# A change to a kernel

A Trainium2 kernel in raw Bass. Each change is traced through the code before it is run; then its result is given, and at the end why.

## The inputs

From the reference program:

~~~python
D_MODEL = 1024
BATCH = 1
SEQ = 512
DEPTH = 1
GRID_W = 64
CTX_LEN = 256
HEAD_DIM = 64
NA_WIDTH = D_MODEL // 2
NA_HEADS = NA_WIDTH // HEAD_DIM
NA_WIN_ROWS = 8
NA_WIN_COLS = 16
LRU_WIDTH = D_MODEL - NA_WIDTH
LRU_BLOCKS = 8
LRU_BLOCK = LRU_WIDTH // LRU_BLOCKS
CONV_W = 4
CONV_LEFT = (CONV_W - 1) // 2
LRU_C = 8.0
MIX_WIDTH = NA_WIDTH + LRU_WIDTH
IN_COLS = 3 * NA_WIDTH + 2 * LRU_WIDTH
SPLITS = (NA_WIDTH, 2 * NA_WIDTH, 3 * NA_WIDTH, 3 * NA_WIDTH + LRU_WIDTH)
N_EXPERTS = 16
N_GROUPS = 4
EXPERTS_PER_GROUP = N_EXPERTS // N_GROUPS
TOP_K = 2
EXPERT_FF = D_MODEL // 2
N_MOD = 6
ATTN_SCALE = HEAD_DIM ** -0.5
EPS = 1e-6
NEG_INF = -1e30
kernel_name = "hybrid_natten_rglru_groupmoe_dit"
~~~

The reference program's inputs, by name, type and shape:

~~~text
x: float32 [1, 512, 1024]
c: float32 [1, 1024]
ctx: float32 [1, 256, 1024]
c_ctx: float32 [1024]
w_mod: float32 [1, 1024, 6144]
b_mod: float32 [1, 6144]
norm_mix: float32 [1, 1024]
norm_ffn: float32 [1, 1024]
w_in: float32 [1, 1024, 2560]
w_out: float32 [1, 1024, 1024]
q_gain: float32 [1, 64]
k_gain: float32 [1, 64]
na_bias: float32 [1, 8, 15, 31]
conv_w: float32 [1, 4, 512]
conv_b: float32 [1, 512]
lru_w_r: float32 [1, 2, 8, 64, 64]
lru_b_r: float32 [1, 2, 512]
lru_w_i: float32 [1, 2, 8, 64, 64]
lru_b_i: float32 [1, 2, 512]
lru_lambda: float32 [1, 2, 512]
router_w: float32 [1024, 16]
router_b: float32 [16]
exp_w1: float32 [1, 16, 1024, 512]
exp_w3: float32 [1, 16, 1024, 512]
exp_w2: float32 [1, 16, 512, 1024]
~~~

## The kernel

This version passes the check below. Parts that the changes do not touch are left out, as marked.

~~~python
import concourse.bass as bass
from concourse import mybir
from contextlib import ExitStack
F32 = mybir.dt.float32
F32R = mybir.dt.float32r
I32 = mybir.dt.int32
U32 = mybir.dt.uint32
ALU = mybir.AluOpType
ACT = mybir.ActivationFunctionType
AX = mybir.AxisListType
P = 128
D = 1024
KD = D // P
T = 512
C = 256
NT = T // P
NC = C // P
GW = 64
GR = T // GW
# ... lines 20 to 22 left out
KW = 16
# ... lines 24 to 26 left out
NE = 16
# ... lines 28 to 31 left out
QC = P // GR
KC = 2 * KW
KCOL0 = [0, QC - KW // 2, 2 * QC - KW // 2, GW - KC]
BROW = (GR - 1) * TC + QC + KC
PAD = 64
UL = 1 + C + 3 + T + 2
UO = UL - 3
XO = C + 3
R = 32
CB = P // R
# ... lines 42 to 48 stand in the diff
C_BMOD, C_NMIX, C_NFFN, C_CW, C_CB, C_BR, C_BI, C_LAM, C_C, C_CC, C_QG, C_KG, NCOL = (
    0, 48, 56, 64, 80, 84, 92, 100, 108, 116, 124, 125, 126)
def build(nc, x, c, ctx_in, c_ctx, w_mod, b_mod, norm_mix, norm_ffn, w_in, w_out, q_gain, k_gain, na_bias,
# ... lines 52 to 60 stand in the diff
    with ctx:
        def sb(name, shape, dt=F32):
            return ctx.enter_context(nc.sbuf_tensor(name, shape, dt))
        def sem(name):
            return ctx.enter_context(nc.semaphore(name))
        def placed(name, words, shape):
            tensor = sb(name, shape)
            return tensor, nc.sbuf_base - 4 * words
        ring, ring_at = placed("ring", NSLOT * CH, [P, NSLOT, CH])
        pre, pre_at = placed("pre", 22560, [P, 22560])
        hx, hx_at = placed("hx", 6144, [P, 6144])
        mix, mix_at = placed("mix", 2 * MW * T, [P, 2 * MW, T])
        gax = sb("gax", [P, D])
# ... lines 74 to 76 left out
        ones = sb("ones", [P, P])
# ... lines 78 to 84 left out
        small = sb("small", [P, 64])
# ... lines 86 to 102 left out
        rows = pre[0:NCOL, LT0:LT0 + P]
        hxT = hx[:, :].rearrange("p (k t) -> p k t", k=KD)
        x2 = hx[:, 0:4096].rearrange("p (j d) -> p j d", j=NT)
# ... lines 106 to 108 left out
        qsq = mixf[:, 0:2 * W].rearrange("p (b t) -> p b t", b=2)
        knat = mixf[:, 2 * W:4 * W].rearrange("p (b t) -> p b t", b=2)
        mod_row = pre[:, 6144:8192]
        row_sum = small[:, 32:34]
        ffn_row = small[:, 36:60].rearrange("p (z k) -> p z k", z=3)
        hsum = sb("hsum", [P, 2, 2, H])
        ytmp = pre[:, 15872:15872 + 512]
        sq_out = pre[:, 20480:20480 + D]
# ... lines 117 to 185 stand in the diff
        csem = [sem(f"expert_chunk{i}") for i in range(11)]
        def cols(w, n0, n=512):
            return w[:, n0:n0 + n].rearrange("(k p) n -> p k n", p=P)
        wm, wi, wo = w_mod[0], w_in[0], w_out[0]
        GB = (0, 1)
        YB = (2, 7)
        XB = ((0, 1), (3, 4), (0, 1), (3, 4))
        LB = (5, 5, 5, 6)
# ... lines 194 to 214 left out
        PW = 256
# ... lines 216 to 221 left out
        NH = len(homes)
# ... lines 223 to 230 left out
        H_, Y_ = B[2], B[5]
# ... lines 232 to 245 left out
        def _(sp):
            for r0, n, src in param_rows[5:]:
                sp.dma_start(pre[r0:r0 + n, LT0:LT0 + P], src).then_inc(rows_in, 16)
            for j in range(NT):
                sp.dma_start(xs[:, j, :], x[0, P * j:P * (j + 1), :]).then_inc(xsem[j], 16)
            for j in range(NC):
                sp.dma_start(xs[:, NT + j, :], ctx_in[0, P * j:P * (j + 1), :]).then_inc(xsem[NT + j], 16)
            def pieces(n0, n1):
                for n in range(n0, n1):
                    if n < 2:
                        sp.wait_ge(mod_ps, 4)
                    else:
                        sp.wait_ge(macc, n - 1)
                    sp.dma_start(piece(n), cols(wm, 2 * D + PW * n, PW)).then_inc(psem[n % 2], 16)
            for i, (name, src, s_, free) in enumerate(stream):
                if name == "q":
                    pieces(0, 8)
                if name == "o0":
                    pieces(8, 12)
                if free:
                    sp.wait_ge(*free)
                sp.dma_start(ring[:, s_, :].rearrange("p (k n) -> p k n", k=KD), src).then_inc(wsem[s_], 16)
# ... lines 268 to 274 stand in the diff
                                         "(p k) n -> p k n", p=P)).then_inc(csem[n % NH], 16)
# ... lines 276 to 281 stand in the diff
            fetch(1)
            sp.wait_ge(macc, NP)
            fetch(2)
            sp.wait_ge(sc_max, 2 * NPAIR)
            sp.wait_ge(sc_ps, 2 * NPAIR)
            fetch(3)
            fetch(4)
# ... lines 289 to 312 stand in the diff
            link_n = [0]
            def link(ins):
                link_n[0] += 1
                ins.then_inc(pch, 1)
                pool.wait_ge(pch, link_n[0])
            link(g.memset(ident[:], 0.0))
            g.affine_select(out=ident[:], in_=ident[:], compare_op=ALU.not_equal, fill=1.0, base=0,
                            pattern=[[-1, P]], channel_multiplier=1).then_inc(ident_s, 1)
            g.memset(ones[:], 1.0).then_inc(consts_ready, 1)
            g.memset(epsc[:], EPS).then_inc(consts_ready, 1)
# ... lines 323 to 332 stand in the diff
            pool.wait_ge(gw_z, 3)
            g.dma_start(gax[0:1, :], b_mod[0:1, 2 * D:3 * D]).then_inc(misc_in, 16)
            g.dma_start(gfx[0:1, :], b_mod[0:1, 5 * D:6 * D]).then_inc(misc_in, 16)
            _, landed, val = chunk("mod3")
            pool.wait_ge(landed, val)
            for d in range(2):
                for gi, w in enumerate((lru_w_r, lru_w_i)):
                    for q in range(2):
                        g.dma_start(pre[HD * q:HD * (q + 1), 13568:15616].rearrange(
                            "p (d g m n) -> p d g m n", d=2, g=2, m=MW)[:, d, gi, :, HD * q:HD * (q + 1)],
                            w[0, d].rearrange("(m q) k n -> q k m n", q=2)[q]).then_inc(gw_in, 16)
            tz = table.rearrange("(a b) -> a b", a=1)
            link(g.memset(l_h[0:1, 0:PAD], 0.0))
            g.dma_start(tz[:, 0:PAD], l_h[0:1, 0:PAD]).then_inc(tab_in, 16)
            g.dma_start(tz[:, PAD + H * TR * TC:2 * PAD + H * TR * TC], l_h[0:1, 0:PAD]).then_inc(tab_in, 16)
            g.dma_start(l_i[0:H, 0:TR * TC], na_bias[0].rearrange("h a b -> h (a b)")).then_inc(tab_z, 16)
            pool.wait_ge(tab_z, 16)
            link(g.tensor_copy(l_q[0:H, 0:TR * TC], l_i[0:H, 0:TR * TC][:, ::-1]))
            g.dma_start(tz[:, PAD:PAD + H * TR * TC].rearrange("a (h k) -> (a h) k", h=H),
                        l_q[0:H, 0:TR * TC]).then_inc(tab_in, 16)
# ... lines 353 to 365 left out
            for v, q0 in enumerate((0, QC, GW - QC)):
# ... lines 367 to 371 left out
                for h in range(H):
                    dst = bm[:, v, h, :].rearrange("p (j r) -> p r j", r=GR)
                    if v == 0:
                        link(g.affine_select(out=dst, in_=view(h, 0, KC), compare_op=ALU.is_ge, fill=NEG,
                                             base=GR * (KW // 2) + GR - 1, pattern=[[0, GR], [GR, KC]],
                                             channel_multiplier=-1))
# ... lines 378 to 380 left out
                    elif v == 1:
                        link(g.affine_select(out=dst, in_=view(h, 0, KC), compare_op=ALU.is_ge, fill=NEG,
                                             base=GR - 1, pattern=[[0, GR], [GR, KC]], channel_multiplier=-1))
                        link(g.affine_select(out=dst, in_=dst, compare_op=ALU.is_ge, fill=NEG,
                                             base=GR * (KW - 1), pattern=[[0, GR], [-GR, KC]],
                                             channel_multiplier=1))
                    else:
                        link(g.affine_select(out=dst, in_=view(h, 0, KC), compare_op=ALU.is_ge, fill=NEG,
                                             base=GR * (KW + KW // 2 - 1), pattern=[[0, GR], [-GR, KC]],
                                             channel_multiplier=1))
                        link(g.affine_select(out=dst[:, :, 0:KW], in_=dst[:, :, 0:KW], compare_op=ALU.is_ge,
                                             fill=NEG, base=-GR * (KW // 2) + GR - 1,
                                             pattern=[[0, GR], [GR, KW]], channel_multiplier=-1))
            g.nop().then_inc(bm_ready, 1)
            pool.wait_ge(v_ev, NT + NC)
            g.dma_start(V[0:HD, 6:9, :], V[HD:P, 0:3, :]).then_inc(vodd_in, 16)
            g.dma_start(V[HD:P, 6:9, :], V[0:HD, 1:4, :]).then_inc(vodd_in, 16)
            pool.wait_ge(v_ps, NT + NC)
# ... lines 399 to 483 stand in the diff
            for r0, n, src in param_rows[:5]:
                act.dma_start(pre[r0:r0 + n, LT0:LT0 + P], src).then_inc(rows_in, 16)
            for r0, src in ((C_QG, q_gain), (C_KG, k_gain)):
                for q in range(2):
                    act.dma_start(pre[r0:r0 + 1, LT0 + HD * q:LT0 + HD * (q + 1)], src).then_inc(rows_in, 16)
            act.wait_ge(cols_ready, 1)
            a.activation(cs[:].rearrange("p k s -> p s k"),
                         col[:, C_C:C_C + 16].rearrange("p (s k) -> p s k", s=2), ACT.Silu).then_inc(cs_ready, 1)
            act.wait_ge(lam_ready, 1)
            a.activation(lam[:, 1, :], lam[:, 0, :], ACT.Exp, scale=-1.0).then_inc(lam_ready, 1)
            for j in range(NT + NC):
                act.wait_ge(xsem[j], 16)
                a.activation(hx[:, D * j:D * (j + 1)], xs[:, j, :], ACT.Square, accum_out=small[:, j:j + 1]).then_inc(ssq_ready, 1)
            act.wait_ge(ssq_ready, NT + NC)
            act.wait_ge(consts_ready, 3)
            a.activation(small[:, 8:8 + NT + NC], small[:, 0:NT + NC], ACT.Sqrt, scale=1.0 / D,
                         bias=epsc[:]).then_inc(srt_ready, 1)
            def mod_rows(n):
                act.wait_ge(mod_ps, n + 1)
                a.activation(mod_row[:, 512 * n:512 * (n + 1)], B[6][:, :], ACT.Copy).then_inc(mod_ev, 1)
# ... lines 504 to 619 left out
            def router_rows(j, h, done):
# ... lines 621 to 623 left out
                a.activation(h2T[:, j % 2, 4 * h:4 * h + 4, :].rearrange("p k t -> p (k t)"), B[XB[j][h]][:, :],
                             ACT.Copy).then_inc(done, 1)
            square2(2)
            root2(2, 3)
            act.wait_ge(o_ps, NPAIR)
            router_rows(0, 0, h2_ev)
            router_rows(1, 0, h2_ev)
            act.wait_ge(h2_ev2, 2)
# ... lines 632 to 636 left out
            act.wait_ge(logit_in, NT + 1)
            a.activation(rt[:, 0:NT * NE], rt[:, 256:256 + NT * NE], ACT.Sigmoid).then_inc(aff_ready, 1)
            for j in (2, 3):
                act.wait_ge(roots_set, j)
                a.activation(xn[:, j, :].rearrange("p (q h m) -> p h q m", q=CB, h=2),
                             x2[:, j, :].rearrange("p (h q m) -> p h q m", q=CB, h=2), ACT.Copy,
                             scale=small[:, 24 + j:25 + j]).then_inc(xn2_ready, 1)
            a.activation(esil[:, 0:1], epsc[:], ACT.Silu).then_inc(sil_warm, 1)
# ... lines 645 to 703 stand in the diff
            link_n = [0]
            def link(ins):
# ... lines 706 to 713 stand in the diff
                v.memset(uraw[:, m, :], 0.0).then_inc(vz, 1)
# ... lines 715 to 725 stand in the diff
            link(v.tensor_scalar(half_b[:], col[:, C_BR:C_BR + 16], 0.5, None, ALU.mult))
            link(v.tensor_scalar(small[:, 30:31], col[:, C_QG:C_QG + 1], HD ** -0.5, None, ALU.mult))
            link(v.tensor_scalar(lam[:, 5, :], col[:, C_LAM:C_LAM + 8], -1.0, None, ALU.mult))
            v.tensor_tensor(lam[:, 0, :], lam[:, 5, :], col[:, C_LAM:C_LAM + 8], ALU.max).then_inc(lam_ready, 1)
            dve.wait_ge(lam_ready, 2)
            link(v.tensor_scalar(lam[:, 2, :], lam[:, 1, :], 2.0, None, ALU.add))
            link(v.reciprocal(lam[:, 2, :], lam[:, 2, :]))
            link(v.tensor_tensor(lam[:, 2, :], lam[:, 2, :], lam[:, 1, :], ALU.mult))
# ... lines 734 to 742 left out
            v.tensor_scalar(lam[:, 2, :], lam[:, 1, :], -4.0, None, ALU.mult).then_inc(lam_ready, 1)
            v.tensor_scalar(lam[:, 4, :], lam[:, 1, :], 2.0, None, ALU.mult).then_inc(lam_ready, 1)
            dve.wait_ge(srt_ready, 1)
# ... lines 746 to 753 left out
            for half in range(2):
                dve.wait_ge(rows2_ps, half + 1)
                part, aa = mod1[:, 8 * half:8 * half + 8, :], a1[:, 4 * half:4 * half + 4, :]
# ... lines 757 to 767 left out
            def mod_piece(n):
                src = piece(n)
# ... lines 770 to 774 left out
                if quarter in (0, 3):
                    dst = (gax if quarter == 0 else gfx)[:, PW * (n % 4):PW * (n % 4 + 1)]
                else:
                    dst = acct[:, PW * (n % 2):PW * (n % 2 + 1)]
# ... lines 779 to 810 left out
            def kq_evac(i):
                dve.wait_ge(kq_t, i + 1)
                j, dst, gain = (i, kT, col[:, C_KG:C_KG + 1]) if i < NT + NC else (i - NT - NC, qT, small[:, 30:31])
# ... lines 814 to 881 left out
            def broadcast_row(i):
                dst = (gax, gfx)[i // 2]
# ... lines 884 to 919 left out
            def out_rows(p):
# ... lines 921 to 992 left out
            wk = [rt[:, 1100 + 8 * n:1100 + 8 * n + 2 * NT].rearrange("p (k j) -> p k j", k=2) for n in range(4)]
# ... lines 994 to 1037 left out
            ins.then_inc(rank_m, 1)
            oh_both = rt[:, 2 * NTE:4 * NTE].rearrange("p (k j e) -> p k j e", k=2, j=NT)
            picked = rt[:, 5 * NTE:7 * NTE].rearrange("p (k j e) -> p k j e", k=2, j=NT)
            def both(a, w):
                return a.unsqueeze(1).to_broadcast([P, 2, NT, w])
# ... lines 1043 to 1047 left out
            dve.wait_ge(rank_ps, 1)
            link(v.tensor_scalar(ntile.rearrange("p (m g) -> p m g", g=NG),
                                 B[1][:, NTE:NTE + NE].rearrange("p (g m) -> p m g", g=NG), float(R + 1), R / 2 - 0.5,
                                 ALU.max, ALU.add))
            link(v.tensor_scalar(ntile, ntile, ROUND, None, ALU.add))
            link(v.tensor_scalar(ntile, ntile, -ROUND, 1.0 / R, ALU.add, ALU.mult))
            link(v.tensor_tensor_scan(upto, ones[:, 0:NE], ntile, 0.0, ALU.mult, ALU.add))
            link(v.tensor_tensor(basev.rearrange("p (g m) -> p m g", g=NG), upto.rearrange("p (m g) -> p m g", g=NG),
                                 ntile.rearrange("p (m g) -> p m g", g=NG), ALU.subtract))
            link(v.tensor_tensor(picked, oh_both, both(B[1][:, 0:NTE].rearrange("p (j e) -> p j e", j=NT), NE),
                                 ALU.mult))
# ... lines 1059 to 1084 stand in the diff
            link(v.tensor_scalar(half, half, -ROUND / R, -1.0, ALU.add, ALU.add))
            link(v.scalar_tensor_tensor(out=end, in0=half, scalar=4.0, in1=end, op0=ALU.mult, op1=ALU.subtract))
# ... lines 1087 to 1100 stand in the diff
                return ab2[:, z, :].unsqueeze(2).to_broadcast([P, KD, R])
            def blocks(ap):
# ... lines 1103 to 1112 stand in the diff
                if not isinstance(n, int) or n:
                    dve.wait_ge(h_ps, n)
                dve.wait_ge(xm_scaled, n + 1)
                v.tensor_tensor(blocks(hsT), blocks(xm), wide(1), ALU.add).then_inc(hs_ready, 1)
            def gated(n):
                dve.wait_ge(sil_ready, n + 1)
                if not isinstance(n, int) or n:
                    dve.wait_ge(t2_ev, n)
                v.tensor_tensor(eact, esil, H_[:, P:2 * P], ALU.mult).then_inc(act_ready, 1)
                if not isinstance(n, int) or n:
                    dve.wait_ge(yt_ps, n)
                dve.wait_ge(act_ready, n + 1)
# ... lines 1125 to 1137 stand in the diff
            take_rows(0, 1)
            dve.wait_ge(plan_in, 1)
            dve.wait_ge(gf_ev, 1)
            last = dve.value_load(plan[0:1, 3 * NE - 1:3 * NE], min_val=NE // 2 - 1, max_val=MAXT // 4 - 1)
            def tile_step(n):
                shift_rows(n + 1)
                gated(n)
            def take_ahead(h, i):
# ... lines 1146 to 1155 left out
            with dve.Fori(1, last) as h:
                for i in range(4):
                    tile_step(4 * h + i + 1)
                    scaled(h, i)
                    take_ahead(h, i)
            for i in range(2):
                tile_step(4 * last + i + 1)
                scaled(last, i)
                if i < 1:
                    take_ahead(last, i)
# ... lines 1166 to 1171 stand in the diff
            pe.wait_ge(rows_in, 16 * 14)
            pe.wait_ge(ident_s, 1)
            pe.wait_ge(bank_z, 2)
            te.transpose(B[7][:, 0:NCOL], rows, ident[0:NCOL, 0:NCOL]).then_inc(cols_ps, 1)
            def modulation(n):
                slot, s, val = chunk(f"mod{n}")
                pe.wait_ge(s, val)
                if n:
                    pe.wait_ge(mod_ev, n)
# ... lines 1181 to 1184 left out
                ins.then_inc(mod_ps, 1)
            pe.wait_ge(cols_ready, 1)
            pe.wait_ge(cs_ready, 1)
            modulation(0)
            pe.wait_ge(xn_ready, NT + NC)
            for k in range(KD):
                if k >= 3:
                    pe.wait_ge(tr_ev, k - 2)
# ... lines 1193 to 1280 left out
            def broadcast_row(i):
                src = (gax, gfx)[i // 2]
# ... lines 1283 to 1415 left out
            pe.wait_ge(ot_ev, NPAIR)
            logits(3)
            pe.wait_ge(macc, NP)
            pe.wait_ge(x2_ready, 2 * NT)
            for q in range(CB):
                ins = te.matmul(B[7][R * q:R * (q + 1), 0:QD], ones[:, 0:R], gfx[:, QD * q:QD * (q + 1)], start=True,
                                stop=True)
            ins.then_inc(gf_ps, 1)
            pe.wait_ge(rank_m, 1)
            te.matmul(B[1][:, 0:NT * NE], tri[:], sel_m, start=True, stop=False)
# ... lines 1426 to 1437 stand in the diff
                    pe.wait_ge(act_ready, n)
                for k in range(KD):
                    if first and k % 4 == 0:
                        pe.wait_ge(csem[(3 * e + k // 4) % NH], landed_at[3 * e + k // 4])
                    w = chunk13(e, k // 4)
                    for q in range(CB):
                        ins = te.matmul(H_[R * q:R * (q + 1), 0:2 * P].rearrange("p (w n) -> p w n", w=2),
                                        hsT[:, R * k:R * (k + 1)], w[:, k % 4, :, P * q:P * (q + 1)], start=(k == 0),
                                        stop=(k == KD - 1))
                    if k == KD // 2 - 1:
                        ins.then_inc(half_ps, 1)
                ins.then_inc(h_ps, 1)
            def rows_out(n1, e):
                pe.wait_ge(t2_ev, n1)
                pe.wait_ge(y_ev, n1)
                pe.wait_ge(csem[(3 * e + 2) % NH], landed_at[3 * e + 2])
# ... lines 1454 to 1461 left out
            for e in range(NE):
                tiles = pe.value_load(plan[0:1, e:e + 1], min_val=1, max_val=MAXT)
                base = pe.value_load(plan[0:1, NE + ORDER[e]:NE + ORDER[e] + 1], min_val=2, max_val=MAXT) if e else 0
# ... lines 1465 to 1491 left out
~~~

## The check

Each version is built for the chip and then run in the instruction-level simulator with its race detector on. The run must end, and the outputs must be finite and agree with the reference within bounds. A version can fail by a data race, a semaphore race, a deadlock, NaN or inf, wrong values, a read of memory that it has not written, or a refusal by the build. The simulator fills memory that was never written with NaN and refuses most reads of bytes that still belong to an earlier tile.

## Change 1, to the kernel above

~~~diff
--- before.py
+++ after.py
@@ -42,7 +42,6 @@
 QD = D // CB
 MAXT = 60
 ORDER = [EG * (i % NG) + i // NG for i in range(NE)]
-TRASH = T * CB
 ROUND = 1.5 * 2.0 ** 28
 NSLOT = 4
 CH = 4096
@@ -52,9 +51,8 @@
           conv_w, conv_b, lru_w_r, lru_b_r, lru_w_i, lru_b_i, lru_lambda, router_w, router_b,
           exp_w1, exp_w3, exp_w2, out):
     table = nc.dram_tensor("bias_table_padded", (2 * PAD + H * TR * TC,), F32, kind="Internal").ap()
-    xn_dram = nc.dram_tensor("xn_quarters", (TRASH, QD), F32, kind="Internal").ap()
-    out_rows = out[0].rearrange("t (q n) -> (t q) n", q=CB)
-    xn_cols = xn_dram.rearrange("(r c q) n -> c r (q n)", c=GW, q=CB)
+    slot_rows = nc.dram_tensor("slot_rows", (MAXT * R, D), F32, kind="Internal").ap()
+    residual_rows = nc.dram_tensor("residual_rows", (NT, P, D), F32, kind="Internal").ap()
     x_cols = x[0].rearrange("(r c) d -> c r d", c=GW)
     out_cols = out[0].rearrange("(r c) d -> c r d", c=GW)
     ctx = ExitStack()
@@ -117,69 +115,51 @@
         xn = pre[:, 0:4096].rearrange("p (b d) -> p b d", b=NT)
         h2T = pre[:, 13312:15360].rearrange("p (b k t) -> p b k t", b=2, k=KD)
         rt = pre[:, 12288:14336]
-        xg = [pre[:, 20480:20736], hx[:, 4608:4864], hx[:, 5504:5760], hx[:, 5760:6016]]
+        xg = [hx[:, 4096 + 2 * QD * a:4096 + 2 * QD * (a + 1)] for a in range(2)]
         xm = pre[:, 20736:20992]
         hsT = pre[:, 20992:21248]
         esil = pre[:, 21248:21376]
         eact = pre[:, 21376:21504]
         eT = pre[:, 21504:21632]
-        ysb = [pre[:, 21632:21888], pre[:, 21888:22144], hx[:, 4864:5120], hx[:, 5120:5376]]
+        ysb = [gax[:, 2 * QD * a:2 * QD * (a + 1)] for a in range(2)]
         gfx4 = pre[:, 22144:22400]
         rws = pre[:, 22400:22528].rearrange("p (k e) -> p k e", k=KD)
         shift_sum = pre[:, 22528:22528 + NE]
         tri = sb("tri", [P, P])
-        tok_id = sb("tok_id", [P, NT], I32)
-        tok_f = sb("tok_f", [P, NT])
-        tile_n, row_n = sb("tile_n", [P, 2, NT]), sb("row_n", [P, 2, NT])
-        cnt_id = sb("cnt_id", [P, P], I32)[:]
+        slot_of = sb("slot_of", [P, 2 * NT], I32)
         sel_m = rt[:, 256:256 + NT * NE]
         before = rt[:, 1200:1200 + (NT + 1) * NE]
-        oh_row = h2T[:, 1, 0:2, :].rearrange("p k t -> p (k t)").rearrange("p (n r) -> p n r", r=R)
-        oh_tile = pre[:, 14592:14592 + 8 * MAXT].rearrange("p (b n) -> p b n", b=8)
-        oh_val = pre[:, 15424:15424 + 16 * MAXT].rearrange("p (b n) -> p b n", b=8)
         counts = sb("counts", [P, 4, NE])
-        cnt_row = sb("cnt_row", [P, P])
-        slot_tok = nc.alloc_sbuf_tensor_at("slot_tok", [P, 64], I32, offset=hx_at + 4 * 4096)
-        gate_tab = hx[:, 4160:4160 + MAXT]
-        idx_f = hx[:, 4224:4224 + MAXT]
-        cur_g = [nc.alloc_sbuf_tensor_at(f"cur_g{par}", [P, 1], I32, offset=hx_at + 4 * (5408 + 8 * par))
-                 for par in range(4)]
-        cur_s = [nc.alloc_sbuf_tensor_at(f"cur_s{par}", [P, 1], I32, offset=hx_at + 4 * (5376 + 8 * par))
-                 for par in range(4)]
-        cur_r = [nc.alloc_sbuf_tensor_at(f"cur_r{par}", [P, 1], I32, offset=hx_at + 4 * (5440 + 8 * par))
-                 for par in range(4)]
-        rr = [gax[:, QD * i:QD * (i + 1)] for i in range(4)]
-        lane4 = sb("lane4", [P, 1])
-        pad_i = nc.alloc_sbuf_tensor_at("pad_i", [P, 64], I32, offset=hx_at + 4 * 4320)
-        pad_row = hx[:, 4384:4384 + 64]
+        expert_sums = [[ring[:, k, D * j:D * (j + 1)] for j in range(NT)] for k in range(2)]
+        residual_back = pre[:, 2 * CH:3 * CH].rearrange("p (j d) -> p j d", j=NT)
         plan = sb("plan", [1, 3 * NE], I32)
         gatew = sb("gatew", [P, 2, NT])
         B = [ctx.enter_context(nc.psum_tensor(f"bank{i}", [P, 512], F32)) for i in range(8)]
-        names = """pool_step slots_turned vz tr_ev2 xn_out1 rows_in ident_s consts_ready cols_ps cols_ready cs_ready
-            ssq_ready srt_ready xn_ready tr_ps tr_ev mod_ps mod_ev rows2_ps hx_ready lam_ready u_ps
-            u_ev conv_done g_ps g_ev macc red_ps red_ev gbc_ps gbc_ev gate_ps gate_a gate_i gate_t
-            gate_q lru_free lru_done kq_ps kq_sq kq_ss kq_rt kq_ev kq_t kq_done v_ps v_ev vodd_in
-            tab_z tab_in raw_in bm_ready sc_ps sc_max prob_ready prob_done pt_ps pt_ev o_ps ot_ev
-            xr_in y_ps x2_ready sq2 rt2 xn2_ready h2_ps h2_ev lg_ps aff_ready dch ach pch gw_z gw_in
-            rank_m oh_ready oh_used rank_ps plan_in xn_out tok_ready sil_ready t2_ev fin_out misc_in
-            rw_in h_ps hs_ready yt_ps y_ev cur_g_ready cur_s_ready acc_in gf_ps gf_ev lane_set
-            sil_warm pad_ready bank_z row_sum_ready scale_ready hc_ready h2_ev2 rows_taken xm_scaled
-            act_ready ffn_in half_ps rws_ready logit_in roots_set cur_r_ready y_scaled act_step
-            all_out""".split()
-        (pool_step, slots_turned, vz, tr_ev2, xn_out1, rows_in, ident_s, consts_ready, cols_ps,
-         cols_ready, cs_ready, ssq_ready, srt_ready, xn_ready, tr_ps, tr_ev, mod_ps, mod_ev, rows2_ps,
-         hx_ready, lam_ready, u_ps, u_ev, conv_done, g_ps, g_ev, macc, red_ps, red_ev, gbc_ps, gbc_ev,
-         gate_ps, gate_a, gate_i, gate_t, gate_q, lru_free, lru_done, kq_ps, kq_sq, kq_ss, kq_rt, kq_ev,
-         kq_t, kq_done, v_ps, v_ev, vodd_in, tab_z, tab_in, raw_in, bm_ready, sc_ps, sc_max, prob_ready,
-         prob_done, pt_ps, pt_ev, o_ps, ot_ev, xr_in, y_ps, x2_ready, sq2, rt2, xn2_ready, h2_ps, h2_ev,
-         lg_ps, aff_ready, dch, ach, pch, gw_z, gw_in, rank_m, oh_ready, oh_used, rank_ps, plan_in,
-         xn_out, tok_ready, sil_ready, t2_ev, fin_out, misc_in, rw_in, h_ps, hs_ready, yt_ps, y_ev,
-         cur_g_ready, cur_s_ready, acc_in, gf_ps, gf_ev, lane_set, sil_warm, pad_ready, bank_z,
-         row_sum_ready, scale_ready, hc_ready, h2_ev2, rows_taken, xm_scaled, act_ready, ffn_in,
-         half_ps, rws_ready, logit_in, roots_set, cur_r_ready, y_scaled, act_step, all_out) = [sem(n) for n in names]
-        xg_in = [sem(f"rows_in{par}") for par in range(4)]
-        y_in = [sem(f"sums_in{par}") for par in range(4)]
-        r_in = [sem(f"old_rows_in{par}") for par in range(4)]
+        names = """
+            vz tr_ev2 rows_in ident_s consts_ready cols_ps cols_ready cs_ready ssq_ready srt_ready xn_ready
+            tr_ps tr_ev mod_ps mod_ev rows2_ps hx_ready lam_ready u_ps u_ev conv_done g_ps g_ev macc red_ps
+            red_ev gbc_ps gbc_ev gate_ps gate_a gate_i gate_t gate_q lru_free lru_done kq_ps kq_sq kq_ss
+            kq_rt kq_ev kq_t kq_done v_ps v_ev vodd_in tab_z tab_in raw_in bm_ready sc_ps sc_max prob_ready
+            prob_done pt_ps pt_ev o_ps ot_ev xr_in y_ps x2_ready sq2 rt2 xn2_ready h2_ps h2_ev lg_ps
+            aff_ready dch ach pch gw_z gw_in rank_m rank_ps plan_in sil_ready t2_ev misc_in rw_in h_ps
+            hs_ready yt_ps y_ev gf_ps gf_ev sil_warm bank_z row_sum_ready scale_ready hc_ready h2_ev2
+            rows_taken xm_scaled act_ready ffn_in half_ps rws_ready logit_in roots_set slots_turned res_out
+            slots_out res_back sums_added act_step pool_step all_out slots_filled""".split()
+        (
+         vz, tr_ev2, rows_in, ident_s, consts_ready, cols_ps, cols_ready, cs_ready, ssq_ready, srt_ready,
+         xn_ready, tr_ps, tr_ev, mod_ps, mod_ev, rows2_ps, hx_ready, lam_ready, u_ps, u_ev, conv_done, g_ps,
+         g_ev, macc, red_ps, red_ev, gbc_ps, gbc_ev, gate_ps, gate_a, gate_i, gate_t, gate_q, lru_free,
+         lru_done, kq_ps, kq_sq, kq_ss, kq_rt, kq_ev, kq_t, kq_done, v_ps, v_ev, vodd_in, tab_z, tab_in,
+         raw_in, bm_ready, sc_ps, sc_max, prob_ready, prob_done, pt_ps, pt_ev, o_ps, ot_ev, xr_in, y_ps,
+         x2_ready, sq2, rt2, xn2_ready, h2_ps, h2_ev, lg_ps, aff_ready, dch, ach, pch, gw_z, gw_in, rank_m,
+         rank_ps, plan_in, sil_ready, t2_ev, misc_in, rw_in, h_ps, hs_ready, yt_ps, y_ev, gf_ps, gf_ev,
+         sil_warm, bank_z, row_sum_ready, scale_ready, hc_ready, h2_ev2, rows_taken, xm_scaled, act_ready,
+         ffn_in, half_ps, rws_ready, logit_in, roots_set, slots_turned, res_out, slots_out, res_back,
+         sums_added, act_step, pool_step, all_out,
+         slots_filled) = [sem(n) for n in names]
+        xg_in = [sem(f"rows_in{a}") for a in range(2)]
+        y_out = [sem(f"sums_out{a}") for a in range(2)]
+        back_in = [sem(f"sums_back{j}") for j in range(NT)]
         xsem = [sem(f"x_in{j}") for j in range(NT + NC)]
         psem = [sem(f"mod_piece{i}") for i in range(2)]
         wsem = [sem(f"chunk_in{i}") for i in range(NSLOT)]
@@ -268,7 +248,9 @@
             pieces(12, NP)
             def fetch(n):
                 e, part = n // 3, n % 3
-                if part < 2:
+                if n == 3 * NE:
+                    sp.dma_start(residual_back, residual_rows.rearrange("j p d -> p j d")).then_inc(res_back, 16)
+                elif part < 2:
                     for w, src in enumerate((exp_w1, exp_w3)):
                         sp.dma_start(chunk13(e, part)[:, :, w, :],
                                      src[0, ORDER[e], 512 * part:512 * (part + 1), :].rearrange(
@@ -276,6 +258,10 @@
                 else:
                     sp.dma_start(chunk2(e), exp_w2[0, ORDER[e]].rearrange("(p k) n -> p k n", p=P)).then_inc(
                         csem[n % NH], 16)
+            sp.wait_ge(consts_ready, 1)
+            for n in range(MAXT * R // P):
+                sp.dma_start(slot_rows[P * n:P * (n + 1)].rearrange("p (k n) -> p k n", k=KD),
+                             ones[:].unsqueeze(1).to_broadcast([P, KD, P])).then_inc(slots_filled, 16)
             sp.wait_ge(lru_done, MW)
             fetch(0)
             sp.wait_ge(v_ps, NT + NC)
@@ -289,24 +275,23 @@
             sp.wait_ge(y_ps, 2 * NT)
             for n in range(5, 8):
                 fetch(n)
-            sp.wait_ge(xn_out, 8 * NT)
-            sp.wait_ge(xn_out1, 8 * NT)
+            sp.wait_ge(slots_out, 16 * 2 * NT)
             fetch(8)
             sp.wait_ge(h2_ps, 2 * NT)
-            sp.wait_ge(acc_in, 16 * NT)
-            sp.wait_ge(slots_turned, 1)
-            sp.wait_ge(xg_in[0], 16)
-            sp.wait_ge(xg_in[1], 16)
+            sp.wait_ge(res_out, 16 * NT)
             fetch(9)
+            sp.wait_ge(plan_in, 1)
             fetch(10)
-            sp.wait_ge(plan_in, 1)
-            for n in range(NH, 3 * NE):
+            for n in range(NH, 3 * NE + 1):
                 e, part = (n - NH) // 3, (n - NH) % 3
                 if part == 0 or n == NH:
                     after = sp.value_load(plan[0:1, NE + ORDER[e + 1]:NE + ORDER[e + 1] + 1], min_val=2, max_val=MAXT)
                 sp.wait_ge((half_ps, h_ps, yt_ps)[part], after)
                 fetch(n)
-            sp.wait_ge(all_out, 1)
+            for j in range(NT):
+                sp.wait_ge(sums_added, 2 * (j + 1))
+                sp.dma_start(out_cols[QC * j:QC * (j + 1)], expert_sums[0][j]).then_inc(all_out, 16)
+            sp.wait_ge(all_out, 16 * NT)
         @block.gpsimd
         def _(pool):
             g = nc.gpsimd
@@ -323,10 +308,6 @@
             link(g.memset(tri[:], 1.0))
             g.affine_select(out=tri[:], in_=tri[:], compare_op=ALU.is_gt, fill=0.0, base=0,
                             pattern=[[1, P]], channel_multiplier=-1).then_inc(consts_ready, 1)
-            link(g.iota(tok_id[:], [[QC, NT]], base=1, channel_multiplier=GW))
-            link(g.tensor_copy(tok_f[:], tok_id[:]))
-            link(g.iota(cnt_id, [[1, P]], base=0, channel_multiplier=0))
-            g.tensor_copy(cnt_row[:], cnt_id).then_inc(tok_ready, 1)
             g.memset(gax[:], 0.0).then_inc(gw_z, 1)
             g.memset(gfx[:], 0.0).then_inc(gw_z, 1)
             g.memset(pre[:, 13568:15616], 0.0).then_inc(gw_z, 1)
@@ -399,85 +380,29 @@
             for j in range(NT):
                 g.dma_start(x2[:, j, :],
                             x_cols[QC * j:QC * (j + 1)]).then_inc(xr_in, 16)
-            for j in range(NT):
-                pool.wait_ge(xn2_ready, j + 1)
-                g.dma_start(xn_cols[QC * j:QC * (j + 1)], xn[:, j, :]).then_inc((xn_out, xn_out1)[j % 2], 16)
             pool.wait_ge(x2_ready, 2 * NT)
             for j in range(NT):
-                g.dma_start(out_cols[QC * j:QC * (j + 1)], x2[:, j, :]).then_inc(acc_in, 16)
-            link(g.iota(pad_i[:], [[0, 16], [P, 4]], base=TRASH, channel_multiplier=1))
-            link(g.tensor_copy(pad_row, pad_i[:]))
-            pool.wait_ge(lane_set, CB)
-            g.tensor_tensor(pad_row, pad_row, lane4[:].to_broadcast([P, 64]), ALU.subtract).then_inc(pad_ready, 1)
-            def gather(index, par):
-                g.indirect_dma_start(out=xg[par], out_offset=None, in_=xn_dram, in_offset=bass.IndirectOffsetOnAxis(
-                    ap=index.bitcast(U32), axis=0), bounds_check=TRASH - 1, oob_is_err=False).then_inc(xg_in[par], 16)
-            def old_rows(par):
-                g.indirect_dma_start(out=rr[par], out_offset=None, in_=out_rows, in_offset=bass.IndirectOffsetOnAxis(
-                    ap=cur_r[par][:].bitcast(U32), axis=0), bounds_check=TRASH - 1, oob_is_err=False).then_inc(r_in[par], 16)
-            def scatter(par):
-                g.indirect_dma_start(out=out_rows, out_offset=bass.IndirectOffsetOnAxis(
-                    ap=cur_s[par][:].bitcast(U32), axis=0), in_=ysb[par], in_offset=None, bounds_check=TRASH - 1,
-                    oob_is_err=False).then_inc(y_in[par], 16)
-            pool.wait_ge(xn_out, 8 * NT)
-            pool.wait_ge(xn_out1, 8 * NT)
+                g.dma_start(residual_rows[j], x2[:, j, :]).then_inc(res_out, 16)
+            pool.wait_ge(xn2_ready, NT)
             pool.wait_ge(slots_turned, 1)
-            for n in range(4):
-                gather(slot_tok[:, n:n + 1], n)
+            pool.wait_ge(slots_filled, 16 * (MAXT * R // P))
+            for k in range(2):
+                for j in range(NT):
+                    g.indirect_dma_start(out=slot_rows, out_offset=bass.IndirectOffsetOnAxis(
+                        ap=slot_of[:, NT * k + j:NT * k + j + 1].bitcast(U32), axis=0), in_=xn[:, j, :], in_offset=None,
+                        bounds_check=MAXT * R - 1, oob_is_err=False).then_inc(slots_out, 16)
             pool.wait_ge(plan_in, 1)
-            pool.wait_ge(acc_in, 16 * NT)
             last = pool.value_load(plan[0:1, 3 * NE - 1:3 * NE], min_val=NE // 2 - 1, max_val=MAXT // 4 - 1)
-            def fetch_rows(h, i):
-                indexed = pool.snap(4 * h + i - 3)
-                pool.wait_ge(cur_g_ready, indexed)
+            stored = pool.snap(64 * last + 64)
+            for a in range(2):
+                pool.wait_ge(y_out[a], stored)
                 pool.sem_inc(pool_step, 1)
-                gather(cur_g[i][:], i)
-            def fetch_old(h, i):
-                if isinstance(h, int):
-                    pool.wait_ge(cur_r_ready, 4 * h + i + 1)
-                else:
-                    indexed = pool.snap(4 * h + i + 1)
-                    pool.wait_ge(cur_r_ready, indexed)
-                pool.sem_inc(pool_step, 1)
-                old_rows(i)
-            def store_rows(h, i):
-                indexed, scaled, stored = (pool.snap(n) for n in (4 * h + i + 1, 4 * h + i + 2, 16 * h))
-                pool.wait_ge(cur_s_ready, indexed)
-                pool.wait_ge(y_ev, scaled)
-                pool.wait_ge(y_in[i], stored)
-                pool.sem_inc(pool_step, 1)
-                scatter(i)
-            pool.wait_ge(cur_g_ready, 1)
-            gather(cur_g[0][:], 0)
-            fetch_old(0, 0)
-            fetch_old(0, 1)
-            for i in range(4):
-                pool.wait_ge(cur_g_ready, i + 2)
-                gather(cur_g[(i + 1) % 4][:], (i + 1) % 4)
-                fetch_old((i + 2) // 4, (i + 2) % 4)
-                pool.wait_ge(cur_s_ready, i + 1)
-                pool.wait_ge(y_ev, i + 2)
-                scatter(i)
-            with pool.Fori(1, last) as h:
-                for i in range(4):
-                    if i < 3:
-                        fetch_rows(h + 1, i + 1)
-                    else:
-                        fetch_rows(h + 2, 0)
-                    if i < 2:
-                        fetch_old(h, i + 2)
-                    else:
-                        fetch_old(h + 1, i - 2)
-                    store_rows(h, i)
-            for i in range(4):
-                if i < 2:
-                    fetch_old(last, i + 2)
-                store_rows(last, i)
-            for i in range(4):
-                landed = pool.snap(16 * last + 16)
-                pool.wait_ge(y_in[i], landed)
-                pool.sem_inc(pool_step, 1)
-            pool.sem_inc(all_out, 1)
+            for j in range(NT):
+                for k in range(2):
+                    g.indirect_dma_start(out=expert_sums[k][j], out_offset=None, in_=slot_rows,
+                                         in_offset=bass.IndirectOffsetOnAxis(
+                                             ap=slot_of[:, NT * k + j:NT * k + j + 1].bitcast(U32), axis=0),
+                                         bounds_check=MAXT * R - 1, oob_is_err=False).then_inc(back_in[j], 16)
         @block.scalar
         def _(act):
             a = nc.scalar
@@ -645,59 +570,56 @@
             def gate_half(n):
                 act.wait_ge(h_ps, n + 1)
                 a.activation(esil, H_[:, 0:P], ACT.Silu).then_inc(sil_ready, 1)
-            def gather_index(h, i):
-                act.wait_ge(xg_in[i], 16 * h)
-                act.wait_ge(rows_taken, 4 * h + i - 3)
-                a.activation(cur_g[i][:], slot_tok[:, bass.ds(4 * h + i, 1)], ACT.Copy).then_inc(cur_g_ready, 1)
-            def old_index(h, i):
+            def slot_tiles(h, a):
+                return slot_rows[bass.ds((4 * h + 2 * a) * R, 2 * R), :].rearrange("(i t) (q n) -> t q i n", i=2, q=CB)
+            def load_rows(h, a):
                 if not isinstance(h, int) or h:
-                    act.wait_ge(r_in[i], 16 * h)
+                    act.wait_ge(rows_taken, 4 * h + 2 * a - 2)
                     act.sem_inc(act_step, 1)
-                a.activation(cur_r[i][:], slot_tok[:, bass.ds(4 * h + i, 1)], ACT.Copy).then_inc(cur_r_ready, 1)
-            def scatter_index(h, i):
-                if not isinstance(h, int) or h:
-                    act.wait_ge(y_in[i], 16 * h)
-                    act.sem_inc(act_step, 1)
-                a.activation(cur_s[i][:], slot_tok[:, bass.ds(4 * h + i, 1)], ACT.Copy).then_inc(cur_s_ready, 1)
+                src = slot_tiles(h, a)
+                for q in range(CB):
+                    act.dma_start(xg[a][R * q:R * (q + 1), :].rearrange("t (i n) -> t i n", i=2),
+                                  src[:, q]).then_inc(xg_in[a], 16)
+            def store_sums(h, a):
+                act.wait_ge(y_ev, 4 * h + 2 * a + 3)
+                act.sem_inc(act_step, 1)
+                dst = slot_tiles(h, a)
+                for q in range(CB):
+                    act.dma_start(dst[:, q],
+                                  ysb[a][R * q:R * (q + 1), :].rearrange("t (i n) -> t i n", i=2)).then_inc(y_out[a], 16)
             act.wait_ge(sil_warm, 1)
-            act.wait_ge(slots_turned, 1)
+            act.wait_ge(slots_out, 16 * 2 * NT)
+            load_rows(0, 0)
+            load_rows(0, 1)
             act.wait_ge(plan_in, 1)
             last = act.value_load(plan[0:1, 3 * NE - 1:3 * NE], min_val=NE // 2 - 1, max_val=MAXT // 4 - 1)
             def activation(gt):
                 if not isinstance(gt, int) or gt:
                     act.wait_ge(act_ready, gt)
                 gate_half(gt)
-            def index_ahead(h, i):
-                if i < 2:
-                    gather_index(h + 1, i + 2)
-                else:
-                    gather_index(h + 2, i - 2)
-            old_index(0, 0)
-            old_index(0, 1)
-            gather_index(1, 0)
             activation(0)
-            gather_index(1, 1)
-            old_index(0, 2)
-            for i in range(4):
-                activation(i + 1)
-                index_ahead(0, i)
-                old_index((i + 3) // 4, (i + 3) % 4)
-                scatter_index(0, i)
+            load_rows(1, 0)
+            activation(1)
+            activation(2)
+            load_rows(1, 1)
+            activation(3)
+            store_sums(0, 0)
             with act.Fori(1, last) as h:
-                for i in range(4):
-                    activation(4 * h + i + 1)
-                    index_ahead(h, i)
-                    if i < 1:
-                        old_index(h, i + 3)
-                    else:
-                        old_index(h + 1, i - 1)
-                    scatter_index(h, i)
-            for i in range(3):
-                activation(4 * last + i + 1)
-                if i < 1:
-                    old_index(last, i + 3)
-                scatter_index(last, i)
-            scatter_index(last, 3)
+                activation(4 * h)
+                load_rows(h + 1, 0)
+                activation(4 * h + 1)
+                store_sums(h - 1, 1)
+                activation(4 * h + 2)
+                load_rows(h + 1, 1)
+                activation(4 * h + 3)
+                store_sums(h, 0)
+            activation(4 * last)
+            activation(4 * last + 1)
+            store_sums(last - 1, 1)
+            activation(4 * last + 2)
+            activation(4 * last + 3)
+            store_sums(last, 0)
+            store_sums(last, 1)
         @block.vector
         def _(dve):
             v = nc.vector
@@ -706,8 +628,6 @@
                 link_n[0] += 1
                 ins.then_inc(dch, 1)
                 dve.wait_ge(dch, link_n[0])
-            for q in range(CB):
-                v.memset(lane4[R * q:R * (q + 1), :], float(q - CB)).then_inc(lane_set, 1)
             v.memset(B[6][:, :], 0.0).then_inc(bank_z, 1)
             v.memset(B[7][:, :], 0.0).then_inc(bank_z, 1)
             for m in range(2):
@@ -715,11 +635,6 @@
             dve.wait_ge(ident_s, 1)
             v.tensor_reduce(row_sum, ident[:].rearrange("p (q r) -> p r q", q=4)[:, 0:2, :], AX.X,
                             ALU.add).then_inc(row_sum_ready, 1)
-            dve.wait_ge(tok_ready, 1)
-            link(v.tensor_scalar(small[:, 60:61], tok_f[:, 0:1], 1.0 / (GR * GW), -0.4375 - 1.0 / (GR * GW), ALU.mult, ALU.add))
-            link(v.tensor_scalar(small[:, 60:61], small[:, 60:61], ROUND / R, None, ALU.add))
-            link(v.tensor_scalar(small[:, 60:61], small[:, 60:61], -ROUND / R, 1.0 - GR * GW, ALU.add, ALU.mult))
-            link(v.tensor_scalar(tok_f[:], tok_f[:], small[:, 60:61], None, ALU.add))
             dve.wait_ge(cols_ps, 1)
             v.tensor_copy(col[:], B[7][:, 0:NCOL]).then_inc(cols_ready, 1)
             dve.wait_ge(cols_ready, 1)
@@ -1059,26 +974,8 @@
             link(v.tensor_reduce(wk[0], picked, AX.X, ALU.add))
             link(v.tensor_tensor(picked, oh_both, both(basev.unsqueeze(1).to_broadcast([P, NT, NE]), NE), ALU.mult))
             link(v.tensor_reduce(wk[1], picked, AX.X, ALU.add))
-            link(v.tensor_scalar(wk[2], wk[0], 0.5 - R / 2, ROUND, ALU.add, ALU.add))
-            link(v.tensor_scalar(wk[2], wk[2], -ROUND, None, ALU.add))
-            link(v.scalar_tensor_tensor(out=tile_n[:], in0=wk[2], scalar=1.0 / R, in1=wk[1], op0=ALU.mult,
-                                        op1=ALU.add))
-            link(v.tensor_tensor(row_n[:], wk[0], wk[2], ALU.subtract))
-            dve.wait_ge(tok_ready, 1)
-            tile_f, row_f = (a[:].rearrange("p k j -> p (k j)") for a in (tile_n, row_n))
-            def match(dst, numbers, n0, n1, w):
-                return v.tensor_tensor(dst[:, n0:n1, :], cnt_row[:, 0:w].unsqueeze(1).to_broadcast([P, n1 - n0, w]),
-                                       numbers[:, n0:n1].unsqueeze(2).to_broadcast([P, n1 - n0, w]), ALU.is_equal)
-            link(match(oh_tile, tile_f, 0, 2 * NT, MAXT))
-            v.tensor_tensor(oh_val[:, :, 0:MAXT].rearrange("p (k j) n -> p k j n", k=2),
-                            oh_tile.rearrange("p (k j) n -> p k j n", k=2),
-                            both(tok_f[:].unsqueeze(2).to_broadcast([P, NT, MAXT]), MAXT),
-                            ALU.mult).then_inc(oh_ready, 1)
-            v.tensor_tensor(oh_val[:, :, MAXT:2 * MAXT], oh_tile,
-                            gatew[:].rearrange("p k j -> p (k j)").unsqueeze(2).to_broadcast([P, 2 * NT, MAXT]),
-                            ALU.mult).then_inc(oh_ready, 1)
-            match(oh_row, row_f, 0, 2 * NT, R).then_inc(oh_ready, 1)
-            link(v.memset(slot_tok[:, MAXT:64], 0))
+            v.scalar_tensor_tensor(out=slot_of[:].rearrange("p (k j) -> p k j", k=2), in0=wk[1], scalar=float(R),
+                                   in1=wk[0], op0=ALU.mult, op1=ALU.add).then_inc(slots_turned, 1)
             end, half = (a[:, NE - 1:NE] for a in (upto, halves_n))
             link(v.tensor_scalar(half, end, 0.25, 0.375, ALU.mult, ALU.add))
             link(v.tensor_scalar(half, half, ROUND / R, None, ALU.add))
@@ -1087,14 +984,6 @@
             link(v.scalar_tensor_tensor(out=ntile[:, NE - 1:NE], in0=end, scalar=4.0, in1=ntile[:, NE - 1:NE],
                                         op0=ALU.add, op1=ALU.add))
             v.tensor_copy(plan[0:1, :], counts[0:1, 1:4, :].rearrange("p a e -> p (a e)")).then_inc(plan_in, 1)
-            dve.wait_ge(oh_used, 1)
-            found = B[6][:, 0:MAXT]
-            dve.wait_ge(pad_ready, 1)
-            link(v.scalar_tensor_tensor(out=idx_f, in0=found, scalar=0.0, in1=pad_row[:, 0:MAXT], op0=ALU.is_equal,
-                                        op1=ALU.mult))
-            link(v.scalar_tensor_tensor(out=idx_f, in0=found, scalar=float(CB), in1=idx_f, op0=ALU.mult, op1=ALU.add))
-            v.tensor_scalar(slot_tok[:, 0:MAXT], idx_f, lane4[:], None, ALU.add).then_inc(slots_turned, 1)
-            link(v.tensor_copy(gate_tab, B[6][:, MAXT:2 * MAXT]))
             dve.wait_ge(gf_ps, 1)
             v.tensor_copy(gfx4, B[7][:, 0:QD]).then_inc(gf_ev, 1)
             def wide(z):
@@ -1103,10 +992,10 @@
                 return ap.rearrange("p (b t) -> p b t", b=KD)
             def take_rows(h, i):
                 n = 4 * h + i
-                dve.wait_ge(xg_in[i], 16 * h + 16)
+                dve.wait_ge(xg_in[i // 2], 64 * h + 64)
                 if not isinstance(n, int) or n:
                     dve.wait_ge(hs_ready, n)
-                v.transpose(xm.rearrange("p (h k t) -> p h k t", h=2, k=4), xg[i].rearrange("p (h t k) -> p h k t", h=2, k=4)).then_inc(rows_taken, 1)
+                v.transpose(xm.rearrange("p (h k t) -> p h k t", h=2, k=4), xg[i // 2][:, QD * (i % 2):QD * (i % 2 + 1)].rearrange("p (h t k) -> p h k t", h=2, k=4)).then_inc(rows_taken, 1)
                 dve.wait_ge(rows_taken, n + 1)
                 v.tensor_tensor(blocks(xm), blocks(xm), wide(0), ALU.mult).then_inc(xm_scaled, 1)
             def shift_rows(n):
@@ -1125,13 +1014,10 @@
                 v.transpose(eT.rearrange("p (b t) -> p b t", b=4), eact.rearrange("p (t b) -> p b t", b=4)).then_inc(t2_ev, 1)
             def scaled(h, i):
                 if not isinstance(h, int) or h:
-                    dve.wait_ge(y_in[i], 16 * h)
+                    dve.wait_ge(y_out[i // 2], 64 * h)
                 dve.wait_ge(yt_ps, 4 * h + i + 1)
-                v.scalar_tensor_tensor(out=ysb[i], in0=Y_[:, 0:QD], scalar=gate_tab[:, bass.ds(4 * h + i, 1)],
-                                       in1=gfx4, op0=ALU.mult, op1=ALU.mult).then_inc(y_scaled, 1)
-                dve.wait_ge(r_in[i], 16 * h + 16)
-                dve.wait_ge(y_scaled, 4 * h + i + 1)
-                v.tensor_tensor(ysb[i], ysb[i], rr[i], ALU.add).then_inc(y_ev, 1)
+                v.tensor_tensor(ysb[i // 2][:, QD * (i % 2):QD * (i % 2 + 1)], Y_[:, 0:QD], gfx4,
+                                ALU.mult).then_inc(y_ev, 1)
             dve.sem_inc(y_ev, 1)
             take_rows(0, 0)
             shift_rows(0)
@@ -1166,6 +1052,15 @@
             gated(4 * last + 3)
             scaled(last, 2)
             scaled(last, 3)
+            dve.wait_ge(res_back, 16)
+            for j in range(NT):
+                dve.wait_ge(back_in[j], 32)
+                for k, base in enumerate((residual_back, None)):
+                    if k:
+                        dve.wait_ge(sums_added, 2 * j + 1)
+                    v.scalar_tensor_tensor(out=expert_sums[0][j], in0=expert_sums[k][j], scalar=gatew[:, k, j:j + 1],
+                                           in1=expert_sums[0][j] if k else base[:, j, :], op0=ALU.mult,
+                                           op1=ALU.add).then_inc(sums_added, 1)
         @block.tensor
         def _(pe):
             te = nc.tensor
@@ -1426,12 +1321,6 @@
             te.matmul(B[1][:, 0:NT * NE], ones[:], before[:, 0:NT * NE], start=False, stop=True)
             te.matmul(B[1][:, NT * NE:(NT + 1) * NE], ones[:], before[:, NT * NE:(NT + 1) * NE], start=True,
                       stop=True).then_inc(rank_ps, 1)
-            pe.wait_ge(oh_ready, 3)
-            for n in range(2 * NT):
-                for q in range(CB):
-                    ins = te.matmul(B[6][R * q:R * (q + 1), 0:2 * MAXT], oh_row[:, n, :], oh_val[:, n, :],
-                                    start=(n == 0), stop=(n == 2 * NT - 1))
-            ins.then_inc(oh_used, 1)
             def products(n, e, first):
                 pe.wait_ge(hs_ready, n + 1)
                 if not isinstance(n, int) or n:
~~~

### Trace

1. Hunks in order.
 - Constants: `TRASH` goes. DRAM `xn_quarters` becomes `slot_rows` (1920 x 1024) and `residual_rows` (4 x 128 x 1024).
 - Buffers: `xg` becomes two tiles at hx 4096..5119 and `ysb` two halves of `gax`. `slot_of` [P,8] I32 is new. `expert_sums` lies in ring slots 0 and 1, `residual_back` in pre 8192..12287. Token and index tables go.
 - Semaphores: `y_out`, `back_in`, `slots_out`, `slots_filled`, `res_out`, `res_back`, `sums_added`.
 - SP: fills `slot_rows` with ones, adds fetch 48, and writes the output.
 - Pool: saves the residual, scatters `xn`, and gathers the sums at the end.
 - ACT: tile loads and stores replace the index copies.
 - DVE: `slot_of`, an ungated `scaled`, and a final combination. PE: the one-hot product into B[6] goes.

2. Fill: is `ones` written when SP reads it? `consts_ready` is raised first by `g.memset(ones[:], 1.0)`, then by `epsc` and `tri` on the same queue. The Trainium skill (GPSIMD page) calls each Q7 core strict FIFO, with completion needing all eight, so the first increment belongs to `ones`. MAXT*R//P = 15 DMAs each cover 128 rows of 8 x 128 words, 1920 rows in all. Pool waits `slots_filled` at 16*15 = 240 before scattering. Padding slots therefore hold finite ones, and no row is unwritten.

3. Slot numbers: `in0=wk[1], scalar=float(R), in1=wk[0]`. The old code rounded wk[0] - 15.5 to a multiple of 32 and divided by 32: rank 0 and rank 31 gave 0, rank 32 gave 1. So wk[0] is a zero-based rank and wk[1] a tile base, and R*base + rank is the same slot. It is below 1920, exact in fp32, and unique per assignment. Both sources are linked before the read. `slots_turned` rises once, on the write.

4. Scatter: Pool waits `xn2_ready` NT, `slots_turned` and the fill. Each of eight scatters sends 128 rows of `xn[:, j, :]`; index column NT*k+j matches the "(k j)" layout. SP frees `xn` for fetch(8) only at `slots_out` 128. The x2 copies finish by `res_out` 64 before fetch(9). ACT's reads of x2 for `xn` precede `xn2_ready`, hence `slots_out`, hence fetch(9). Fetch(10) waits `plan_in`, whose DVE instruction follows the reads of rank scratch in `rt`; DVE is FIFO. The PE one-hot reader of `oh_row` and `oh_val` is gone with its waits.

5. Load layout: `"(i t) (q n) -> t q i n"` then `src[:, q]` gives [32,2,256], equal to the destination `xg[a][R*q:R*(q+1)]`. Quarter q still lands on partitions 32q.., so the transpose sees its old layout. Each load is four DMAs, 64 counts. `take_rows` waits 64h+64. Reload (h+1,a) waits `rows_taken` at 4h+2a+2, meaning tiles 4h+2a and 4h+2a+1 are both taken. Hence no two loads share a pending count, and no tile is overwritten early.

6. Stores: `y_ev` starts at 1, so after tile n it is n+2. Store (h,a) waits 4h+2a+3, exactly tile 4h+2a+1. The DVE rewrite of `ysb[a]` waits `y_out[a]` 64h, all stores through h-1. At h=0 no wait is needed. Could a store overwrite rows not loaded yet? Each store covers only tiles whose loads DVE waited for; later tiles use other rows.

7. Does the new ACT order deadlock? The visible tail and `take_ahead` are consistent with DVE doing, in step s: shift s+2, gate s+1, scale s, take s+3; part of the prologue is left out.
 - Prologue: `load_rows(1, 0)` needs tiles 0 and 1 taken, which does not need activation 1. `load_rows(1, 1)` needs 4 takes; tile 3 is taken after gate 1, for which activation 1 was issued. Store (0,0) needs `y_ev` 3, tile 1, after gate 2; activation 2 was issued.
 - Middle h=3: load (4,0) wants 14 takes, tile 13, in step 10 with gate 11; activations through 12 are issued. Store (2,1) wants `y_ev` 13, tile 11, step 11, gate 12; activation 12 is issued. Load (4,1) wants 16 takes, tile 15, step 12, gate 13; issued. Scaling tile 12 wants `y_out[0]` 192, store (2,0), issued at the end of the previous trip. Store (3,0) wants tile 13, gate 14; activation 14 is issued.
 - End: store (last-1,1) precedes activation 4last+2, so scaling (last,2) finds 64last. Store (last,0) wants tile 4last+1, gate 4last+2, issued. The last store wants `y_ev` 4last+5 = (4last+4)+1.
 No cycle appears.

8. Address limits: at last = 14 the final tile pair starts at (56+2)*32 = 1856 and ends at 1920, the exact size. In the loop h+1 reaches last. Whether the builder bounds `h` by last-1 or by a looser value is not shown; that is a small remaining build risk.

9. PSUM: `scaled` is `tensor_tensor` with one PSUM input, Y_, and one SBUF input, which the Trainium skill (PSUM page) allows. `y_ev` now sits on the sole Y_ reader, so `rows_out` stays protected. With the PE block removed, `products` still waits `hs_ready`, which comes after DVE's rank reads. B[6] loses a writer and its reader together.

10. Reuse of ring: can a gather overwrite weights in use? Pool waits both `y_out` at 64last+64, equal to last+1 stores. Those follow every `y_ev`, hence every `yt_ps`, hence every PE weight read. Fetch 48 is no weight chunk. Ring slots 0 and 1 are dead.

11. Fetch 48: e = 12, part = 1, so SP waits `h_ps` at the base of ORDER[13]. This frees chunk 37 = 48-11, assuming 11 homes as `csem` suggests. `residual_back` must then be home 4 (or one already free); `homes` is left out, so this cannot be confirmed. The region is a CH-aligned 4096-word block of `pre`, consistent with a home. The read of `residual_rows` follows SP's `res_out` wait.

12. Combination: DVE waits `res_back` 16 and `back_in[j]` 32, the total of both gathers. First sums0*gate0 + residual, then, after `sums_added` 2j+1, sums1*gate1 + sums0. `gatew` has its own tensor. Gate moved after the gfx product is the same arithmetic. xn, x2 and `slot_of` share partition and j, so tokens match `out_cols`. SP waits 2(j+1) before each output and 64 at the end.

13. Weighing: the riskiest new access is the gather into ring slots and from rewritten `slot_rows`, closed by `pool.wait_ge(y_out[a], stored)`. Unseen points are the home of `residual_back`, the builder's bound on `h` and part of the DVE prologue. No certain fault emerged; the forecast is a pass.

Verdict before the run: it passes the check (chance of passing: 80 in 100).

### Result

The version passed the check. It also gave the right result on a Trainium2 chip.

## Why change 1 passed

A near version produced NaN or inf:

~~~text
NonfiniteError: slot_rows has 7424 nan elements, 45.3125%
~~~

From that version to this one (the hunks that bear on the fault; 6 others are left out):

~~~diff
--- before.py
+++ after.py
@@ -259,4 +259,8 @@
                     sp.dma_start(chunk2(e), exp_w2[0, ORDER[e]].rearrange("(p k) n -> p k n", p=P)).then_inc(
                         csem[n % NH], 16)
+            sp.wait_ge(consts_ready, 1)
+            for n in range(MAXT * R // P):
+                sp.dma_start(slot_rows[P * n:P * (n + 1)].rearrange("p (k n) -> p k n", k=KD),
+                             ones[:].unsqueeze(1).to_broadcast([P, KD, P])).then_inc(slots_filled, 16)
             sp.wait_ge(lru_done, MW)
             fetch(0)
@@ -382,4 +386,5 @@
             pool.wait_ge(xn2_ready, NT)
             pool.wait_ge(slots_turned, 1)
+            pool.wait_ge(slots_filled, 16 * (MAXT * R // P))
             for k in range(2):
                 for j in range(NT):
~~~

The weakest place is padding. The eight scatters write 8 × 128 = 1024 rows, while `slot_rows` has MAXT*R = 1920, so 896 rows receive no token. `load_rows` still reads whole pairs of tiles, padding included.

The passing version fills all rows first: 15 DMAs of 128 rows copy `ones` into `slot_rows`, and Pool's `pool.wait_ge(slots_filled, 16 * (MAXT * R // P))`, a wait for 240, holds the scatters until the fill has landed. That wait also stops a late fill from erasing a token. ACT loads only after `slots_out` reaches 128, so it sees filled or scattered rows.

The near version lacks both the fill and the wait. Its message fits one quarter load: 7424 / 0.453125 = 16384 = 64 rows × 256 columns, and 7424 / 256 = 29 unwritten rows. The message names only `slot_rows`; the reading DMA is likely one issued by `load_rows`. The deciding rule is the check's: memory never written holds NaN. The message confirms it.

Padding results are harmless later: the final gathers use only `slot_of`, which names assigned slots. The near version on a chip is not run.

The trace in hindsight. Step 2 decided it: 15 fills, 1920 rows and the wait for 240, so "no row is unwritten". One citation in it is false: "(GPSIMD page) calls each Q7 core strict FIFO". That page gives completion by all eight cores; "per-Q7 strict FIFO" stands on the TensorE page. The counts in steps 3, 5 to 8 and 10 to 12 recompute as stated.

Step 7 rested on a partly left-out DVE prologue, step 8 on an unseen bound for `h`, and step 11 on the left-out `homes`. The passing run leaves no build refusal, deadlock or overwritten `residual_back` for its inputs. The trace named no second fault.

To carry over. When token rows are scattered into padded DRAM tiles that are then loaded whole, check that the padding rows are written beforehand and that the scatter waits for that fill to land.
